# A change to a kernel

A Trainium2 kernel in Tile. Each change is traced through the code before it is run; then its result is given, and at the end why.

## The inputs

From the reference program:

~~~python
D_MODEL = 2048
BATCH = 1
SEQ = 256
DEPTH = 2
N_EVEN = (DEPTH + 1) // 2
N_ODD = DEPTH // 2
SSD_WIDTH = D_MODEL
SSD_HEAD_DIM = 64
SSD_HEADS = SSD_WIDTH // SSD_HEAD_DIM
SSD_GROUPS = 4
SSD_STATE = 128
SSD_CONV = 4
SSD_CHUNK = 256
SSD_CONV_DIM = SSD_WIDTH + 2 * SSD_GROUPS * SSD_STATE
ATT_HEADS = 16
ATT_HEAD_DIM = 128
ATT_WIDTH = ATT_HEADS * ATT_HEAD_DIM
MOBA_BLOCK = 256
MOBA_TOPK = 3
MOBA_Q_CHUNK = 64
ROPE_THETA = 500000.0
ROPE_DIM = ATT_HEAD_DIM // 4
_Z_END = SSD_WIDTH
_XBC_END = _Z_END + SSD_CONV_DIM
_DT_END = _XBC_END + SSD_HEADS
_Q_END = _DT_END + ATT_WIDTH
_K_END = _Q_END + ATT_WIDTH
_V_END = _K_END + ATT_WIDTH
IN0_WIDTH = _V_END + ATT_WIDTH
SPLITS0 = (_Z_END, _XBC_END, _DT_END, _Q_END, _K_END, _V_END)
MIX0_WIDTH = SSD_WIDTH + ATT_WIDTH
S5_WIDTH = D_MODEL
S5_GROUP = 16
S5_GROUPS = S5_WIDTH // S5_GROUP
S5_STATE = 64
S5_SCAN_CHUNK = 128
S5_C_STD = 0.5
DEEPNORM_ALPHA = (2 * DEPTH) ** 0.25
DEEPNORM_BETA = (8 * DEPTH) ** -0.25
~~~

The reference program's inputs, by name, type and shape:

~~~text
x: float32 [1, 256, 2048]
in0_w: float32 [1, 2048, 13344]
conv_w: float32 [1, 4, 3072]
conv_b: float32 [1, 3072]
dt_bias: float32 [1, 32]
a_log: float32 [1, 32]
ssd_d: float32 [1, 32]
ssd_norm_g: float32 [1, 2048]
out0_w: float32 [1, 4096, 2048]
in1_w: float32 [1, 2048, 4096]
s5_lam_re: float32 [1, 128, 64]
s5_lam_im: float32 [1, 128, 64]
s5_log_dt: float32 [1, 128]
s5_b_re: float32 [1, 128, 64, 16]
s5_b_im: float32 [1, 128, 64, 16]
s5_c_re: float32 [1, 128, 16, 64]
s5_c_im: float32 [1, 128, 16, 64]
s5_d: float32 [1, 2048]
glu_w: float32 [1, 2048, 4096]
out1_w: float32 [1, 2048, 2048]
ln_g: float32 [2, 2048]
ln_b: float32 [2, 2048]
~~~

## The kernel

This version passes the check below. Parts that the changes do not touch are left out, as marked.

~~~python
import math
from collections import deque
from contextlib import ExitStack
import numpy as np
import concourse.bass as bass
from concourse import mybir
F32 = mybir.dt.float32
F32R = mybir.dt.float32r
AF = mybir.ActivationFunctionType
OP = mybir.AluOpType
PSUM = bass.MemoryType.PSUM
DRAM = bass.MemoryType.DRAM
P = 128
S = 256
D = 2048
KT = D // P
UK = 2
CU = KT // UK
ALPHA = 4.0 ** 0.25
NKEEP = 6
WARM0 = 70
WARM1 = 60
EPS = 1e-5
NEG = -1e30
SCALE = 128.0 ** -0.5
MAGIC = 12582912.0
# ... lines 27 to 29 left out
PI_LIM = 3.1415925
SLOT = np.array([[8 * (q // 4) + 4 * (q % 2) + 2 * ((q // 2 % 2) ^ h) + q // 2 % 2 for q in range(64)] for h in range(2)])
GORDER = [16 * h + p + 8 * i for h in range(8) for p in range(8) for i in range(2)]
class Pair(list):
    def __init__(self, both, parts):
        super().__init__(parts)
        self.both = both
CONST = {}
PARAM = {}
def _fields(table, spec):
    at = 0
    for name, n in spec:
        table[name] = (at, at + n)
        at += n
    return at
NCONST = _fields(CONST, [("ident", 128), ("causal", 256), ("tril", 128), ("shift", 384),
                         ("kmask", 16), ("sgn", 2), ("rope", 256), ("sel", 32)])
NPARAM = _fields(PARAM, [("convw", 96), ("convb", 24), ("normg", 16), ("ln0g", 16), ("ln0b", 16),
                         ("ssdd", 32), ("dtb", 1), ("alog", 1), ("s5d", 64)])
def _constants():
    c = np.zeros((P, NCONST), np.float32)
    def put(name, a):
        lo, hi = CONST[name]
        c[: a.shape[0], lo:hi] = a.reshape(a.shape[0], -1)
# ... lines 54 to 73 left out
    put("sel", np.tile(np.eye(32, dtype=np.float32), (2, 1)))
    return c
def _chunk(w):
    k, n = w.shape
    return w.reshape(k // (UK * P), UK, P, n // 512, 512).transpose(3, 0, 2, 1, 4).reshape(-1, P, UK * 512)
# ... lines 79 to 108 left out
    def put(name, m):
        lo, hi = PARAM[name]
        pr[: m.shape[0], lo:hi] = m.reshape(m.shape[0], -1)
# ... lines 112 to 120 left out
    def two(m):
        m = np.broadcast_to(m, (128, 64))[GORDER]
        dup = np.concatenate([m.T, m.T], 0)
        pair = m[SLOT].transpose(0, 2, 1).reshape(P, 64)
        return np.concatenate([dup, pair, pair], 1)
# ... lines 126 to 138 left out
def trunk(tc, io, out):
    nc = tc.nc
    V, A, G, T = nc.vector, nc.scalar, nc.gpsimd, nc.tensor
    count = [0]
    def nm(s):
        count[0] += 1
        return f"{s}_{count[0]}"
    with ExitStack() as top:
        enter = top.enter_context
        cst = enter(tc.tile_pool(name="cst", bufs=1))
        slot = enter(tc.tile_pool(name="slot", bufs=1))
        st = enter(tc.tile_pool(name="st", bufs=4))
        main = enter(tc.tile_pool(name="main", bufs=1, space=PSUM))
        dram = enter(tc.tile_pool(name="dram", bufs=1, space=DRAM))
        ct = cst.tile([P, NCONST], F32, name="consts")
        pt = cst.tile([P, NPARAM], F32, name="params")
        def C(name):
            lo, hi = CONST[name]
            return ct[:, lo:hi]
        def PR(name):
            lo, hi = PARAM[name]
            return pt[:, lo:hi]
        ident = C("ident")
        def aux():
            return auxp.tile([P, 512], F32, tag="aux", name=nm("aux"))
        def big(tag, shape, dt=F32):
            return slot.tile(shape, dt, tag=tag, name=nm(tag))
        units = []
        for name in ("wi0", "wo0", "wi1", "wglu", "wo1"):
            units += [io[name][i] for i in range(io[name].shape[0])]
        ready = {}
        nsplit = [0]
        early = {}
        last = {}
        keep = [None, range(0)]
        def split_to(i):
            while nsplit[0] <= min(i, len(units) - 1):
                n = nsplit[0]
                if n in early:
                    early.pop(n)()
                raw = st.tile([P, UK, 512], F32, tag="raw", name=nm("raw"))
                if n == 0:
                    wh = st.tile([P, UK, 512], F32R, tag="wh", name=nm("wh"))
                    wl = st.tile([P, UK, 512], F32R, tag="wl", name=nm("wl"))
                    for k in range(UK):
                        xpart(k)
                        nc.sync.dma_start(raw[:, k, :], units[n][:, k * 512 : k * 512 + 512])
                        A.activation(wh[:, k, :], raw[:, k, :], AF.Copy)
                        V.tensor_tensor(wl[:, k, :], raw[:, k, :], wh[:, k, :].bitcast(F32), op=OP.subtract)
                    ready[n] = (wh, wl)
                    nsplit[0] += 1
                    continue
                nc.sync.dma_start(raw.rearrange("p k n -> p (k n)"), units[n])
                pool, th, tl = (keep[0], f"wh{n % 8}", f"wl{n % 8}") if n in keep[1] else (st, "wh", "wl")
                wh = pool.tile([P, UK, 512], F32R, tag=th, name=nm("wh"))
                last["a"] = A.activation(wh, raw, AF.Copy)
                wl = pool.tile([P, UK, 512], F32R, tag=tl, name=nm("wl"))
                last["v"] = V.tensor_tensor(wl, raw, wh.bitcast(F32), op=OP.subtract)
                ready[n] = (wh, wl)
                nsplit[0] += 1
        jobs = deque()
        back = deque()
        goal = [0, 0.0]
        unit = [0]
        turnno = [0]
        def pump(left):
            n = -(-len(jobs) // max(left, 1))
            for _ in range(n):
                jobs.popleft()()
            if back:
                goal[1] += len(back) / max(goal[0] - unit[0], 1)
            while back and goal[1] >= 1.0:
                back.popleft()()
                goal[1] -= 1.0
        def drain():
            while jobs:
                jobs.popleft()()
        def finish():
            while back:
                back.popleft()()
            goal[1] = 0.0
        def banks():
            turnno[0] += 1
            both = main.tile([P, 2, 512], F32, tag=f"m{turnno[0] % 2}", name=nm("main"))
            return Pair(both, [both[:, o, :] for o in range(2)])
        def xmm(ps, o, wpair, j, hk, start, stop):
            (xh, xl), k = hk
            wh, wl = wpair
            sl = slice(o * P, o * P + P)
            for i, (l, r) in enumerate(((xh, wh), (xh, wl), (xl, wh))):
                T.matmul(ps[o], l[:, k, sl], r[:, j, :], start=start and i == 0, stop=stop and i == 2)
        def wmm(ps, u, nu, hl, wpair):
            pv = [p.rearrange("p (f n) -> p f n", n=S) for p in ps]
            wh, wl = wpair
            steps = [(j, o) for j in range(UK) for o in range(4)]
            if u == nu - 1:
                steps = [(j, o) for o in range(4) for j in range(UK)]
            for j, o in steps:
                first, end = u == 0 and j == 0, u == nu - 1 and j == UK - 1
                (xh, xl), k = hl(u * UK + j)
                sl = slice(o * P, o * P + P)
                for i, (l, r) in enumerate(((wh, xh), (wh, xl), (wl, xh))):
                    T.matmul(pv[o // 2][:, o % 2, :], l[:, j, sl], r[:, k, :],
                             start=first and i == 0 and o % 2 == 0, stop=end and i == 2 and o % 2 == 1,
                             skip_group_check=True)
        def product(kind, hl, nu=CU, prelude=None):
            ps = banks()
            for u in range(nu):
                if prelude:
                    prelude(u)
                split_to(unit[0] + 3)
                wpair = ready.pop(unit[0])
                if kind == "w":
                    wmm(ps, u, nu, hl, wpair)
                else:
                    last = u == nu - 1
                    steps = [(j, o) for o in range(2) for j in range(UK)] if last else [(j, o) for j in range(UK) for o in range(2)]
                    for j, o in steps:
                        xmm(ps, o, wpair, j, hl(u * UK + j), u == 0 and j == 0, last and j == UK - 1)
                unit[0] += 1
                pump(nu - 1 - u)
            return ps
        def product_pair(hl, between, after):
            pss = [banks(), banks()]
            for lo, hi in ((0, CU - 2), (CU - 2, CU)):
                for n, ps in enumerate(pss):
                    for u in range(lo, hi):
                        split_to(unit[0] + 3)
                        wpair = ready.pop(unit[0])
                        for j in range(UK):
                            for o in range(2):
                                xmm(ps, o, wpair, j, hl(u * UK + j), u == 0 and j == 0, u == CU - 1 and j == UK - 1)
                        unit[0] += 1
                        pump(hi - 1 - u)
                    if hi == CU:
# ... lines 274 to 276 left out
        def product_apart(hl, nu, nk, after):
            ps = banks()
            for u in range(nu - nk):
                split_to(unit[0] + 3 + u)
                wpair = ready.pop(unit[0])
                for j in range(UK):
                    for o in range(2):
                        xmm(ps, o, wpair, j, hl(u * UK + j), u == 0 and j == 0, False)
                unit[0] += 1
                pump(nu - nk - 1 - u)
            drain()
            base = unit[0]
            for o in range(2):
                for i in range(nk):
# ... lines 291 to 298 left out
            for i in range(nk):
                ready.pop(base + i)
            unit[0] += nk
        def transpose4(dst, srcs):
            for i, s in enumerate(srcs):
                T.transpose(dst[:, i * P : i * P + P], s, ident)
        idle = cst.tile([P, 64], F32R, name="idle")
        G.memset(idle.bitcast(F32), 0.0)
        def warm(n):
            px = aux()
            for i in range(n):
                T.matmul(px[:64, 0:64], idle, idle, start=i == 0, stop=i == n - 1)
        xh = big("A", [P, KT, S], F32R)
        xl = big("B", [P, KT, S], F32R)
        wb = [dram.tile([P, 1792], F32, name=f"wb{b}") for b in range(16)]
        rho = cst.tile([P, 64], F32, name="rho")
        mr0 = cst.tile([P, 2, 4], F32, name="mr0")
        mr1 = cst.tile([P, 2, 4], F32, name="mr1")
        st0 = cst.tile([P, 2, 4, 6], F32, name="st0")
        st1 = cst.tile([P, 2, 4, 6], F32, name="st1")
        ax = enter(ExitStack())
        auxp = ax.enter_context(tc.tile_pool(name="auxp", bufs=4, space=PSUM))
        with ExitStack() as l0:
            wk = l0.enter_context(tc.tile_pool(name="wk", bufs=1))
            pp = l0.enter_context(tc.tile_pool(name="pp", bufs=1))
            def a4(shape, dt=F32):
                return wk.tile(shape, dt, tag="a4", bufs=6, name=nm("a4"))
            def b3(shape):
                return wk.tile(shape, F32, tag="b3", bufs=4, name=nm("b3"))
            def c2(shape):
                return wk.tile(shape, F32, tag="c2", bufs=3, name=nm("c2"))
            def xpiece(i):
                def go():
                    xr = a4([P, UK, S])
                    nc.sync.dma_start(xr, io["xt"][:, UK * i : UK * i + UK, :])
                    ks = slice(UK * i, UK * i + UK)
                    A.activation(xh[:, ks, :], xr, AF.Copy)
                    V.tensor_tensor(xl[:, ks, :], xr, xh[:, ks, :].bitcast(F32), op=OP.subtract)
                    if i == 5:
                        nc.sync.dma_start(ct, io["consts"])
                        nc.sync.dma_start(pt, io["params"])
                return go
            for i in range(1, CU):
                early[i] = xpiece(i)
            def xpart(k):
                xr = a4([P, S])
                nc.sync.dma_start(xr, io["xt"][:, k, :])
                A.activation(xh[:, k, :], xr, AF.Copy)
                V.tensor_tensor(xl[:, k, :], xr, xh[:, k, :].bitcast(F32), op=OP.subtract)
            warm(WARM0)
            def xhl(k):
                return (xh, xl), k
            hdt = {}
            def dt_mm():
                wdt = a4([P, KT, 32])
                nc.sync.dma_start(wdt, io["wdt"])
                wdp = wk.tile([P, KT, 64], F32R, tag="a4", bufs=6, name="wdp")
                A.activation(wdp[:, :, 0:32], wdt, AF.Copy)
                V.tensor_tensor(wdp[:, :, 32:64], wdt, wdp[:, :, 0:32].bitcast(F32), op=OP.subtract)
                pdt = hdt["p"] = aux()[:64, :S]
                for k in range(KT):
                    T.matmul(pdt, wdp[:, k, :], xh[:, k, :], start=k == 0, stop=False, skip_group_check=True)
                    T.matmul(pdt[:32], wdp[:, k, 0:32], xl[:, k, :], start=False, stop=k == KT - 1, skip_group_check=True)
            cumhl = wk.tile([P, S], F32R, name="cumhl")
            sel = cst.tile([P, 32], F32R, name="sel")
            G.memset(cumhl[64:128, :].bitcast(F32), 0.0)
            dts = wk.tile([P, 2, 32], F32, name="dts")
            cums = wk.tile([P, 2, 32], F32, name="cums")
            def dt_jobs():
                h = {}
                def soft1():
                    A.activation(sel, C("sel"), AF.Copy)
                    dw = wk.tile([32, 4, S], F32, tag="a4", bufs=6, name="dw")
                    ew = wk.tile([32, 4, S], F32, tag="a4", bufs=6, name="ew")
                    h["d"] = [dw[:, i, :] for i in range(4)]
                    h["e"] = [ew[:, i, :] for i in range(4)]
                    sx, na, e, r = h["d"]
                    A.activation(na, hdt["p"][32:64, :], AF.Copy)
                    V.scalar_tensor_tensor(sx, hdt["p"][0:32, :], PR("dtb")[:32, :], na, op0=OP.add, op1=OP.add)
                    V.scalar_tensor_tensor(na, sx, -1.0, sx, op0=OP.mult, op1=OP.min)
                    A.activation(e, na, AF.Exp)
                    V.tensor_scalar(r, e, 2.0, None, op0=OP.add)
                    V.reciprocal(r, r)
                def soft2():
                    sx, na, e, r = h["d"]
                    u, w2, pl, dtv = h["e"]
                    G.tensor_tensor(u, e, r, op=OP.mult)
                    G.tensor_tensor(w2, u, u, op=OP.mult)
                    G.tensor_scalar(pl, w2, 1.0 / 17, None, op0=OP.mult)
                    for k in range(7, 4, -1):
                        G.tensor_scalar(pl, pl, 1.0 / (2 * k + 1), None, op0=OP.add)
                        G.tensor_tensor(pl, pl, w2, op=OP.mult)
                def soft3():
                    u, w2, pl, dtv = h["e"]
                    for k in range(4, -1, -1):
                        G.tensor_scalar(pl, pl, 1.0 / (2 * k + 1), None, op0=OP.add)
                        G.tensor_tensor(pl, pl, w2 if k else u, op=OP.mult)
                def soft4():
                    sx, na, e, r = h["d"]
                    u, w2, pl, dtv = h["e"]
                    V.tensor_scalar(sx, sx, 0.0, None, op0=OP.max)
                    V.scalar_tensor_tensor(dtv, pl, 2.0, sx, op0=OP.mult, op1=OP.add)
                    ea = wk.tile([32, 1], F32, name="ea")
                    A.activation(ea, PR("alog")[:32, :], AF.Exp)
                    V.tensor_scalar(na, dtv, ea, -1.0, op0=OP.mult, op1=OP.mult)
                    V.memset(e, 1.0)
                    V.tensor_tensor_scan(r, e, na, 0.0, op0=OP.mult, op1=OP.add)
                    A.activation(cumhl[0:32, :], r, AF.Copy)
                    V.tensor_tensor(cumhl[32:64, :], r, cumhl[0:32, :].bitcast(F32), op=OP.subtract)
                def turn():
                    sx, na, e, r = h["d"]
                    u, w2, pl, dtv = h["e"]
                    px = aux()
                    for t in range(2):
                        T.transpose(px[:, t * 32 : t * 32 + 32], dtv[:, t * P : t * P + P], ident[:32, :32])
                        T.transpose(px[:, 64 + t * 32 : 96 + t * 32], r[:, t * P : t * P + P], ident[:32, :32])
                    A.activation(dts.rearrange("p t h -> p (t h)"), px[:, 0:64], AF.Copy)
                    A.activation(cums.rearrange("p t h -> p (t h)"), px[:, 64:128], AF.Copy)
                return [soft1, soft2, soft3, soft4, turn]
            cw = PR("convw").rearrange("p (f k) -> p f k", k=4)
# ... lines 419 to 421 left out
                def tap(f):
                    def go():
                        src = ps[f // 2][:, (f % 2) * S : (f % 2) * S + S]
                        A.activation(acc[:, f, :], src, AF.Identity, bias=cb[:, ft + f : ft + f + 1], scale=cw[:, ft + f, 3:4])
                        for k in (2, 1, 0):
                            sh = 3 - k
                            V.scalar_tensor_tensor(acc[:, f, sh:], src[:, : S - sh], cw[:, ft + f, k : k + 1], acc[:, f, sh:],
                                                   op0=OP.mult, op1=OP.add)
                    return go
# ... lines 431 to 444 left out
            def cb_job(g):
                def go():
                    px = aux()
                    T.matmul(px[:, 0:256], bT[:, g, 0:P], cT[:, g, :], start=True, stop=True)
                    T.matmul(px[:, 256:384], bT[:, g, P:S], cT[:, g, P:S], start=True, stop=True)
                    V.tensor_tensor(cbm[:, g, 0:128], px[:, 0:128], C("tril"), op=OP.mult)
                    A.activation(cbm[:, g, 128:256], px[:, 128:256], AF.Copy)
                    V.tensor_tensor(cbm[:, g, 256:384], px[:, 256:384], C("tril"), op=OP.mult)
                return go
# ... lines 454 to 458 left out
            lam = pp.tile([P, 2, 128, 3], F32, name="lam")
            lap = pp.tile([P, 2, 64, 4], F32, name="lap")
            wri = pp.tile([P, 2, 128], F32, name="wri")
            phi = pp.tile([P, 2, 64], F32, name="phi")
            sgn = C("sgn")[:, 0:1]
            nsg = C("sgn")[:, 1:2]
            def trig_job():
# ... lines 466 to 475 left out
                V.tensor_scalar(kk, th, 1.0 / (2 * math.pi), MAGIC, op0=OP.mult, op1=OP.add)
                V.tensor_scalar(kk, kk, MAGIC, None, op0=OP.subtract)
                for cc in (PI_C1, PI_C2, PI_C3):
                    V.scalar_tensor_tensor(th, kk, -cc, th, op0=OP.mult, op1=OP.add)
                V.tensor_scalar(th, th, PI_LIM, -PI_LIM, op0=OP.min, op1=OP.max)
                A.activation(sn, th, AF.Sin)
                A.activation(sh, th, AF.Sin, scale=0.5)
# ... lines 483 to 490 left out
            def table_job():
# ... lines 492 to 495 left out
                V.tensor_tensor(em, em, co, op=OP.mult)
                V.tensor_tensor(em, em, sh, op=OP.subtract)
                li = sh
                V.tensor_tensor(li, ex, sn, op=OP.mult)
# ... lines 500 to 510 left out
                V.tensor_tensor(th, em, im, op=OP.mult)
                V.tensor_tensor(wi, wi, th, op=OP.subtract)
                V.scalar_tensor_tensor(wi, wi, sgn, t0, op0=OP.mult, op1=OP.mult)
                V.tensor_copy(lam[:, 0, :, 0], lr)
# ... lines 515 to 549 left out
            def block_jobs(b):
                h = {}
                gs = slice(8 * b, 8 * b + 8)
                def bars():
                    bc = h["bc"] = pp.tile([P, 4, 8, 16], F32, tag="bc", name=nm("bc"))
                    nc.sync.dma_start(bc.rearrange("p a g m -> p (a g m)"), io["s5bc"][b].rearrange("p a g m -> p (a g m)"))
                    bb = h["bb"] = pp.tile([P, 3, 8, 16], F32, tag="bb", name=nm("bb"))
                    tm = pp.tile([P, 512], F32, tag="tm", name=nm("tm"))
# ... lines 558 to 567 left out
                def lk(i, k):
                    return lam[:, i, gs, k - 1].unsqueeze(2).to_broadcast([P, 8, 16])
                def fk(i):
                    return lap[:, i, 4 * b : 4 * b + 4, :].unsqueeze(2).to_broadcast([P, 4, 16, 4])
                def efs():
                    bc, bb = h["bc"], h["bb"]
                    et = h["et"] = pp.tile([P, 8, 16, 4], F32, tag="et", name=nm("et"))
                    tm = pp.tile([P, 8, 16, 4], F32, tag="tm", name=nm("tm"))
                    ob = h["ob"] = pp.tile([P, 1024], F32, tag="ob", bufs=2, name=nm("ob"))
# ... lines 577 to 582 left out
                    for r in range(2):
                        fv = ob[:, 512 + 256 * r : 768 + 256 * r].rearrange("p (g m t) -> p g m t", g=4, m=16)
                        tm = pp.tile([P, 4, 16, 4], F32, tag="tm", name=nm("tm"))
# ... lines 586 to 588 left out
                def pes():
# ... lines 590 to 600 left out
                    if b % 2 == 0:
                        ktp[0] = pp.tile([P, 8, 16], F32, tag="kt", name=nm("kt"))
# ... lines 603 to 607 left out
                def mts():
                    kf = ktp[0].rearrange("p a m -> p (a m)")
                    pm = aux()
                    om = pp.tile([P, 512], F32, tag="om", name=nm("om"))
                    for j in range(3):
                        T.matmul(pm[:, j * 128 : j * 128 + 128], C("shift")[:, j * P : j * P + P], kf, start=True, stop=True)
                    mv = om.rearrange("p (k t) -> p t k", t=4)
                    V.tensor_copy(mv[:, 3, :], kf)
                    for j in range(3):
                        A.activation(mv[:, 2 - j, :], pm[:, j * 128 : j * 128 + 128], AF.Copy)
                    for i in range(2):
                        nc.gpsimd.dma_start(wb[b - 1 + i][:, 1024:1280], om[:, 256 * i : 256 * i + 256])
# ... lines 620 to 623 left out
            def xs_jobs(ps, j):
                xT = a4([P, 4, S])
                conv_jobs(ps, 8 + 4 * j, xT)
                def back(t):
                    def go():
                        px = aux()
                        transpose4(px, [xT[:, f, t * P : t * P + P] for f in range(4)])
                        A.activation(xs[:, t, 512 * j : 512 * j + 512], px, AF.Copy)
                    return go
                while held:
                    jobs.append(held.popleft())
                held.extend([back(0), back(1)])
# ... lines 636 to 640 left out
            ssq = wk.tile([P, S], F32, name="ssq")
            ones = wk.tile([P, P], F32, name="ones")
# ... lines 643 to 648 left out
                def bcast():
                    d["px"] = aux()
                    for i, h in heads:
                        T.matmul(d["px"][:, i * 256 : i * 256 + 256], sel[:, h : h + 1].to_broadcast([P, P]), cumhl, start=True, stop=True)
                def decay():
                    df = d["df"] = b3([P, 2, 384])
                    for i, h in heads:
                        pc = d["px"][:, i * 256 : i * 256 + 256]
                        A.activation(df[:, i, 0:256], pc, AF.Relu, bias=cums[:, 0, h : h + 1], scale=-1.0)
                        A.activation(df[:, i, 256:384], pc[:, 128:256], AF.Relu, bias=cums[:, 1, h : h + 1], scale=-1.0)
                    A.activation(df, df, AF.Exp, scale=-1.0)
                def weigh():
                    df = d["df"]
                    for i, h in heads:
                        V.scalar_tensor_tensor(df[:, i, 0:256], df[:, i, 0:256], dts[:, 0, h : h + 1], cbm[:, g, 0:256],
                                               op0=OP.mult, op1=OP.mult)
                        V.scalar_tensor_tensor(df[:, i, 256:384], df[:, i, 256:384], dts[:, 1, h : h + 1], cbm[:, g, 256:384],
                                               op0=OP.mult, op1=OP.mult)
                        dg = df[:, i, :].rearrange("p (b n) -> p b n", b=3)[:, 0:3:2, :]
                        V.scalar_tensor_tensor(dg, ident.unsqueeze(1).to_broadcast([P, 2, P]), PR("ssdd")[:, h : h + 1], dg,
                                               op0=OP.mult, op1=OP.add)
                def apply():
                    if k % 2 == 0:
                        pairy[0] = aux()
                    y = d["y"] = pairy[0]
                    df = d["df"]
                    yp = y[:, (k % 2) * S : (k % 2) * S + S]
                    for i, h in heads:
                        xc = slice(64 * h, 64 * h + 64)
                        yo = yp[64 * i : 64 * i + 64, :]
                        T.matmul(yo, xs[:, 0, xc], df[:, i, 0:256], start=True, stop=False)
                        T.matmul(yo[:, 128:256], xs[:, 1, xc], df[:, i, 256:384], start=False, stop=True)
                def comb():
                    if k % 2 == 1:
                        sv = sz[:, k - 1 : k + 1, :].rearrange("p f n -> p (f n)")
                        V.tensor_tensor(sv, d["y"], sv, op=OP.mult)
                        jk = c2([P, 2, S])
                        A.activation(jk.rearrange("p f n -> p (f n)"), sv, AF.Square)
                        for f in range(2):
                            G.tensor_tensor(ssq, ssq, jk[:, f, :], op=OP.add)
                return [bcast, decay, weigh, apply, comb]
            pairy = [None]
            def skewed(lists):
                n = max(len(x) for x in lists)
                out = []
                for t in range(len(lists) + n - 1):
                    fs = [lists[t - s][s] for s in range(n - 1, -1, -1) if 0 <= t - s < len(lists) and s < len(lists[t - s])]
                    out.append(lambda fs=fs: [f() for f in fs])
                return out
            def rms_job():
                px = aux()[:, 0:S]
                T.matmul(px, ones, ssq, start=True, stop=True)
                V.tensor_scalar(ssq, px, 1.0 / D, EPS, op0=OP.mult, op1=OP.add)
                A.activation(ssq, ssq, AF.Sqrt)
                V.reciprocal(ssq, ssq)
            def scale_job(f):
                def go():
                    for ft in (f, f + 1):
                        V.scalar_tensor_tensor(sz[:, ft, :], sz[:, ft, :], PR("normg")[:, ft : ft + 1], ssq, op0=OP.mult, op1=OP.mult)
                return go
# ... lines 709 to 720 left out
            def rope_jobs(ps, dst):
                def rot(i):
                    def go():
                        pv = ps[i].rearrange("p (f n) -> p f n", n=S)
                        q = dst[:, 2 * i : 2 * i + 2, :]
                        tm = b3([64, 2, S])
                        A.activation(q[64:128], pv[64:128], AF.Copy)
                        V.tensor_tensor(q[0:64], pv[0:64], cosb, op=OP.mult)
                        V.tensor_tensor(tm[0:32], pv[32:64], sinb[32:64], op=OP.mult)
                        V.tensor_tensor(tm[32:64], pv[0:32], sinb[0:32], op=OP.mult)
                        G.tensor_tensor(q[0:64], q[0:64], tm, op=OP.add)
                    return go
                jobs.extend([rot(0), rot(1)])
            def attn_jobs(g, qT, kT, v, sg):
                for hp in range(2):
                    hold = {}
                    def score(i, hp=hp, hold=hold):
                        def go():
                            h = 2 * hp + i
                            if i == 0:
                                hold["sn"] = b3([P, 2, 384])
                                hold["mx"] = wk.tile([P, 4], F32, tag="mx", bufs=2, name=nm("mx"))
                                hold["sm"] = wk.tile([P, 4], F32, tag="sm", bufs=2, name=nm("sm"))
# ... lines 744 to 748 left out
                            V.tensor_tensor_reduce(out=sn[:, i, 0:128], in0=px[:, 0:128], in1=C("causal")[:, 128:256], scale=-SCALE,
                                                   scalar=-NEG, op0=OP.add, op1=OP.min, accum_out=m0)
                            V.tensor_tensor_reduce(out=sn[:, i, 128:384], in0=px[:, 128:384], in1=C("causal"), scale=-SCALE,
                                                   scalar=-NEG, op0=OP.add, op1=OP.min, accum_out=m1)
                            A.activation(sn[:, i, 0:128], sn[:, i, 0:128], AF.Exp, scale=-1.0, bias=m0, accum_out=sm[:, 2 * i : 2 * i + 1])
                            A.activation(sn[:, i, 128:384], sn[:, i, 128:384], AF.Exp, scale=-1.0, bias=m1,
                                         accum_out=sm[:, 2 * i + 1 : 2 * i + 2])
                        return go
                    def turn(i, hp=hp, hold=hold):
                        def go():
                            sn = hold["sn"]
                            if i == 0:
                                hold["pT"] = b3([P, 2, 384])
                            sm = hold["sm"][:, 2 * i : 2 * i + 2]
                            V.reciprocal(sm, sm)
                            V.tensor_scalar(sn[:, i, 0:128], sn[:, i, 0:128], sm[:, 0:1], None, op0=OP.mult)
                            V.tensor_scalar(sn[:, i, 128:384], sn[:, i, 128:384], sm[:, 1:2], None, op0=OP.mult)
                            px = aux()
                            transpose4(px, [sn[:, i, n * P : n * P + P] for n in range(3)])
                            A.activation(hold["pT"][:, i, :], px[:, 0:384], AF.Copy)
                        return go
                    def pv(hp=hp, hold=hold):
# ... lines 771 to 784 left out
                        V.tensor_tensor(sv, px.rearrange("p (i n) -> p i n", i=2), sv, op=OP.mult)
                        A.activation(ybh[:, f : f + 2, :], sv, AF.Copy)
                        V.tensor_tensor(ybl[:, f : f + 2, :], sv, ybh[:, f : f + 2, :].bitcast(F32), op=OP.subtract)
                    jobs.extend([score(0), score(1), turn(0), turn(1), pv])
            for g in range(4):
# ... lines 790 to 796 left out
                v = a4([P, 2, 512])
                jobs.extend([lambda ps=ps, v=v, t=t: A.activation(v[:, t, :], ps[t], AF.Copy) for t in range(2)])
                if g == 0:
                    finish()
                    back.append(rms_job)
                    back.extend([scale_job(2 * f) for f in range(8)])
                    for b in range(16):
                        back.extend(block_jobs(b))
                    goal[0] = unit[0] + 13 * CU + 6 * CU
                ps = product("w", xhl)
                sg = a4([P, 4, S])
# ... lines 808 to 812 left out
            def ya_job(i):
                def go():
                    fs = slice(4 * i, 4 * i + 4)
                    A.activation(yah[:, fs, :], sz[:, fs, :], AF.Copy)
                    V.tensor_tensor(yal[:, fs, :], sz[:, fs, :], yah[:, fs, :].bitcast(F32), op=OP.subtract)
                return go
            for i in range(4):
                jobs.insert(3 * i, ya_job(i))
            def mixhl(k):
                if k < 12:
                    return (yb["h"], yb["l"]), k
                if k < 28:
                    return (yah, yal), k - 12
                return (yb["h"], yb["l"]), k - 16
            def tailhl(k):
                return ((yb["h"], yb["l"]), k) if k < 16 else ((yah, yal), k - 16)
            x1 = {}
            def res0(xr, ps, j, ts):
                t0, t1 = ts[0], ts[-1] + 1
                nc.sync.dma_start(xr[:, t0:t1, :], io["xn"][j][:, t0:t1, :])
                for t in ts:
                    dst = x1[0][:, t, 512 * j : 512 * j + 512]
                    V.scalar_tensor_tensor(dst, xr[:, t, :], ALPHA, ps[t], op0=OP.mult, op1=OP.add)
                    V.bn_stats(st0[:, t, j, :], dst)
# ... lines 837 to 845 left out
        def lnrow(i):
            return io["lnr"][i : i + 1, :].to_broadcast([P, D])
        def norm_stats(stt, mr, t):
            V.bn_aggr(mr[:, t, 0:2], stt[:, t, :, :].rearrange("p a b -> p (a b)"))
            V.tensor_scalar(mr[:, t, 2:3], mr[:, t, 1:2], EPS, None, op0=OP.add)
            A.activation(mr[:, t, 2:3], mr[:, t, 2:3], AF.Sqrt)
            return lambda: V.reciprocal(mr[:, t, 2:3], mr[:, t, 2:3])
        with ExitStack() as lt:
            tp = lt.enter_context(tc.tile_pool(name="tp", bufs=1))
            keep[0], keep[1] = tp, range(unit[0] + 2 * CU - NKEEP, unit[0] + 2 * CU)
            rows = [tp.tile([P, D], F32, name=f"row{i}") for i in range(2)]
            for i in range(2):
                nc.sync.dma_start(rows[i], lnrow(i))
            jobs.append(lambda ps=ps: res0(tp.tile([P, 2, 512], F32, tag="xr", name="xr2"), ps, 2, (0, 1)))
# ... lines 860 to 862 left out
            def step(t, i, stats=None):
# ... lines 864 to 867 left out
                xv = x1n[:, t, sl]
                with ExitStack() as pin:
                    if tail:
                        pin.enter_context(tc.issue_after(tail["v"].ins))
                    V.scalar_tensor_tensor(xv, xv, mr0[:, t, 0:1], rows[0][:, sl], op0=OP.subtract, op1=OP.mult)
                    if stats:
                        stats()
# ... lines 875 to 878 left out
                pv = px.rearrange("p (f c s) -> p f s c", f=4, s=4)
                fs = slice(4 * i, 4 * i + 4)
                hv = x1t["h"][:, fs, :].rearrange("p f (s c) -> p f s c", s=4)[:, :, :, 32 * t : 32 * t + 32]
                lv = x1t["l"][:, fs, :].rearrange("p f (s c) -> p f s c", s=4)[:, :, :, 32 * t : 32 * t + 32]
                A.activation(hv, pv, AF.Copy)
                low = V.tensor_tensor(lv, pv, hv.bitcast(F32), op=OP.subtract)
                if (t, i) in ((0, 1), (1, 0)):
                    tail["v"] = low
            def after0(ps, t):
                def first():
                    with ExitStack() as pin:
                        if tail:
                            pin.enter_context(tc.issue_after(tail["v"].ins))
                        res0(tp.tile([P, 2, 512], F32, tag="xr", name=nm("xr")), ps, 3, (t,))
                    step(t, 0, norm_stats(st0, mr0, t))
                jobs.append(first)
                if t == 0:
                    jobs.append(lambda: step(0, 1))
# ... lines 897 to 900 left out
            def x1hl(k):
                return (x1t["h"], x1t["l"]), k
# ... lines 903 to 905 left out
        with ExitStack() as l1:
            wk = l1.enter_context(tc.tile_pool(name="wk1", bufs=2))
            sp = l1.enter_context(tc.tile_pool(name="sp", bufs=1, space=PSUM))
            def w1(tag, shape, bufs=2, dt=F32):
                return wk.tile(shape, dt, tag=tag, bufs=bufs, name=nm(tag))
            ud = [dram.tile([32, 64, 64], F32, name=f"ud{j}") for j in range(4)]
            yd = [dram.tile([32, 64, 64], F32, name=f"yd{j}") for j in range(4)]
            y5 = {}
            def u_store(ps, j):
                ut = w1("ut", [P, 4, S], 1)
                for i in range(2):
                    A.activation(ut[:, 2 * i : 2 * i + 2, :].rearrange("p f n -> p (f n)"), ps[i], AF.Copy)
                nc.gpsimd.dma_start(ud[j].rearrange("g a c -> (g a c)").rearrange("(f p t) -> p f t", p=P, t=S), ut)
            um = {}
            def u_load(hh):
                j, h = hh // 2, hh % 2
                u = um[hh] = w1("um", [P, 12, 64], 3)
                for i in range(2):
                    src = ud[j][16 * h + 8 * i : 16 * h + 8 * i + 8].rearrange("q a c -> a q c")
                    at = 64 * (1 - i)
                    nc.gpsimd.dma_start(u[64 * i : 64 * i + 64, 0:8, :], src)
                    nc.gpsimd.dma_start(u[at : at + 64, 8:12, :], src[:, 1::2, :])
            steps = {}
            def at(t, f):
                steps.setdefault(t, []).append(f)
            ysd = {}
            def ssm(b):
# ... lines 933 to 935 left out
                def load():
                    wt = d["w"] = w1("wt", [P, 1792], 4)
                    nc.gpsimd.dma_start(wt, wb[b])
                    ph = wt[:, 1280:1792].rearrange("p (a n) -> p a n", a=2)
                    d["cos"] = ph[:, 0, :].unsqueeze(1).to_broadcast([P, 2, 256])
                    d["sin"] = ph[:, 1, :].unsqueeze(1).to_broadcast([P, 2, 256])
                def table():
                    rt = d["rt"] = w1("rt", [P, 4, 64])
                    G.memset(rt[:, :, 0:1], 0.0)
                    G.tensor_copy(rt[:, :, 1:], rho[:, 4 * b : 4 * b + 4].unsqueeze(2).to_broadcast([P, 4, 63]))
                def enc():
                    px = d["x"] = sp.tile([P, 2, 512], F32, tag="enc", name=nm("enc"))
                    wt, u = d["w"], um[b // 2]
                    for q in range(2):
                        for r in range(2):
                            for e, i, at in tiles:
                                a = 2 * q + e
                                T.matmul(px[64 * at : 64 * at + 64, i, r * 128 + q * 64 : r * 128 + q * 64 + 64],
                                         wt[64 * i : 64 * i + 64, a * P + 64 * r : a * P + 64 * r + 64],
                                         u[64 * i : 64 * i + 64, 4 * b2 + a, :], start=True, stop=True)
                def turned(src):
                    p1, p2 = w1("p1", [P, 2, 256]), w1("p2", [P, 2, 256])
                    for p, t in ((p1, d["cos"]), (p2, d["sin"])):
                        if src is None:
                            t4 = t.rearrange("p r (i n) -> p r i n", i=2)
                            sv = d["x"][:, :, 0:256].rearrange("p i (r n) -> p r i n", r=2)
                            V.tensor_tensor(p.rearrange("p r (i n) -> p r i n", i=2), sv, t4, op=OP.mult)
                        else:
                            V.tensor_tensor(p, src, t, op=OP.mult)
                    return p1, p2
                def rec1():
                    p1, p2 = turned(None)
                    V.tensor_tensor(p1[:, 0], p1[:, 0], p2[:, 1], op=OP.add)
                    V.tensor_tensor(p1[:, 1], p1[:, 1], p2[:, 0], op=OP.subtract)
                    d["p"] = p1
                def rec2():
                    rt = d["rt"].rearrange("p a c -> p (a c)")
                    gt = d["g"] = w1("gt", [P, 2, 256])
                    for r in range(2):
                        V.tensor_tensor_scan(gt[:, r, :], rt, d["p"][:, r, :], 0.0, op0=OP.mult, op1=OP.add)
                    p1, p2 = turned(gt)
                    V.tensor_tensor(gt[:, 0], p1[:, 0], p2[:, 1], op=OP.subtract)
                    V.scalar_tensor_tensor(gt[:, 1], p1[:, 1], -1.0, p2[:, 0], op0=OP.mult, op1=OP.subtract)
                def dec():
                    wt, u, gt = d["w"], um[b // 2], d["g"]
                    py = d["y"] = sp.tile([P, 2, 512], F32, tag="dec", name=nm("dec"))
# ... lines 982 to 989 left out
                                    T.matmul(o, wt[rows, 1024 + 64 * a : 1088 + 64 * a], rhs, start=True, stop=False)
                                else:
                                    k = 512 + 256 * (part - 1) + 64 * (2 * i + q)
                                    n = 64 * (2 * i + q)
                                    T.matmul(o[:, 1:64], wt[rows, k : k + 64], gt[rows, part - 1, n : n + 63], start=False, stop=part == 2)
                def act():
                    if b2 == 0:
                        ysd[0] = w1("ys", [P, 2, 4, 64], 1)
                    ys = ysd[0]
                    A.activation(ys[:, :, 2 * b2 : 2 * b2 + 2, :], d["y"][:, :, 0:128].rearrange("p i (q c) -> p i q c", c=64),
                                 AF.Gelu_apprx_tanh)
                    if b2 == 1:
                        dst = yd[j][16 * h : 16 * h + 16].rearrange("(i q e) a c -> e a i q c", i=2, e=2)
                        for i in range(2):
                            nc.gpsimd.dma_start(dst[0, :, i], ys[0:64, i])
                            nc.gpsimd.dma_start(dst[1, :, 1 - i], ys[64:128, i])
                t = 2 * b
                at(t + 4, act)
                at(t + 3, dec)
                at(t + 2, rec2)
                at(t + 1, rec1)
                at(t, enc)
                at(t - 1, table)
                at(t - 2, load)
            def y_load(j):
                y5[j] = w1("ut", [P, 4, S], 1)
                nc.gpsimd.dma_start(y5[j], yd[j].rearrange("g a c -> (g a c)").rearrange("(f p t) -> p f t", p=P, t=S))
            def y_split(j):
                if j == 0:
                    y5["h"] = big("A", [P, KT, S], F32R)
                    y5["l"] = big("B", [P, KT, S], F32R)
                yt = y5[j]
                fs = slice(4 * j, 4 * j + 4)
                with tc.issue_after(last["a"].ins), tc.issue_after(last["v"].ins):
                    A.activation(y5["h"][:, fs, :], yt, AF.Copy)
                    V.tensor_tensor(y5["l"][:, fs, :], yt, y5["h"][:, fs, :].bitcast(F32), op=OP.subtract)
            for b in range(16):
                ssm(b)
                if b % 2 == 0:
                    at(2 * b - 2, lambda b=b: u_load(b // 2))
                if b % 4 == 3:
                    at(2 * b + 6, lambda b=b: y_load(b // 4))
                    at(2 * b + 8, lambda b=b: y_split(b // 4))
            sg1 = wk.tile([P, 2, D], F32, tag="sg1", bufs=1, name="sg1")
            for j in range(8):
                ps = product("w" if j < 4 else "x", x1hl) if j else first1
                if j < 4:
                    jobs.append(lambda ps=ps, j=j: u_store(ps, j))
                else:
                    jobs.append(lambda ps=ps, j=j: A.activation(sg1[:, :, 512 * j - 2048 : 512 * j - 1536], ps.both, AF.Silu))
                if j == 0:
                    back.extend([lambda fs=fs: [f() for f in fs] for t, fs in sorted(steps.items())])
                    goal[0] = unit[0] + 7*CU+10
            def y5hl(k):
                return (y5["h"], y5["l"]), k
            y2h = big("C", [P, KT, S], F32R)
            y2l = big("F", [P, KT, S], F32R)
            def glu_jobs(ps, j):
                d = {}
                def gate():
                    sb = w1("gt", [P, 2, 256])
                    A.activation(sb, ps.both[:, :, 256:512], AF.Sigmoid)
                    t1 = d["t"] = w1("p1", [P, 2, 256])
                    V.tensor_tensor(t1, ps.both[:, :, 0:256], sb, op=OP.mult)
                    V.tensor_tensor(t1, t1, sg1[:, :, 256 * j : 256 * j + 256], op=OP.mult)
                def turn():
                    px = sp.tile([P, 2, 512], F32, tag=("enc", "dec")[j % 2], name=nm("turn"))[:, 0, :]
                    transpose4(px, [d["t"][:, o, f * P : f * P + P] for f in range(2) for o in range(2)])
                    pv = px.rearrange("p (f s c) -> p f s c", f=2, s=4)
                    ho, lo = (y[:, 2 * j : 2 * j + 2, :].rearrange("p f (c s) -> p f s c", s=4) for y in (y2h, y2l))
                    A.activation(ho, pv, AF.Copy)
                    V.tensor_tensor(lo, pv, ho.bitcast(F32), op=OP.subtract)
                rest = lambda: None
                jobs.extend([gate, rest, rest, turn])
            def y2hl(k):
                return (y2h, y2l), k
# ... lines 1066 to 1070 left out
        with ExitStack() as l2:
            tp = l2.enter_context(tc.tile_pool(name="tp2", bufs=1))
            keep[0], keep[1] = tp, range(unit[0] + 2 * CU, unit[0] + 3 * CU)
            gb1 = big("A", [P, 2, D])
            nc.gpsimd.dma_start(gb1[:, 0, :], lnrow(2))
            nc.gpsimd.dma_start(gb1[:, 1, :], lnrow(3))
            def res1(ps, j, t):
                dst = x1[:, t, 512 * j : 512 * j + 512]
                V.scalar_tensor_tensor(dst, dst, ALPHA, ps[t], op0=OP.mult, op1=OP.add)
                V.bn_stats(st1[:, t, j, :], dst)
            for j in range(3):
                ps = product("x", y2hl, prelude=lambda u: split_to(unit[0] + 3 + u) if j == 2 else None) if j else first2
                for t in range(2):
                    jobs.append(lambda ps=ps, j=j, t=t: res1(ps, j, t))
            def after1(ps, t):
                def first():
                    res1(ps, 3, t)
                    norm_stats(st1, mr1, t)()
                    V.scalar_tensor_tensor(mr1[:, t, 3:4], mr1[:, t, 0:1], -1.0, mr1[:, t, 2:3], op0=OP.mult, op1=OP.mult)
                def piece(i):
                    def go():
                        sl = slice(576 * i, min(576 * i + 576, D))
                        xv = x1[:, t, sl]
                        if i == 3:
                            A.activation(xv, xv, AF.Identity, bias=mr1[:, t, 3:4], scale=mr1[:, t, 2:3])
                            G.tensor_tensor(xv, xv, gb1[:, 0, sl], op=OP.mult)
                            G.tensor_tensor(xv, xv, gb1[:, 1, sl], op=OP.add)
                        else:
                            V.scalar_tensor_tensor(xv, xv, mr1[:, t, 0:1], gb1[:, 0, sl], op0=OP.subtract, op1=OP.mult)
                            V.scalar_tensor_tensor(xv, xv, mr1[:, t, 2:3], gb1[:, 1, sl], op0=OP.mult, op1=OP.add)
                        (nc.sync if i % 2 else nc.scalar).dma_start(out[t * P : t * P + P, sl], xv)
# ... lines 1102 to 1106 left out
def kernel(**inputs):
    import concourse.bacc as _bacc
    import concourse.tile as _tile
    from concourse.bass_utils import run_bass_kernel_spmd as _run
    nc = _bacc.Bacc("TRN2", target_bir_lowering=False, num_devices=1)
    arrays, io = {}, {}
    for name, a in _layout(inputs).items():
        arrays[f"in_{name}"] = np.ascontiguousarray(a)
        io[name] = nc.dram_tensor(f"in_{name}", a.shape, mybir.dt.from_np(a.dtype), kind="ExternalInput").ap()
    out = nc.dram_tensor("out_x", (S, D), F32, kind="ExternalOutput").ap()
    with _tile.TileContext(nc, schedule_with_timeline_sim=True) as tc:
        trunk(tc, io, out)
    r = _run(nc, [arrays], core_ids=[0])
    return r.results[0]["out_x"].reshape(1, S, D)
~~~

## The check

Each version is built for the chip and then run in the instruction-level simulator with its race detector on. The run must end, and the outputs must be finite and agree with the reference within bounds. A version can fail by a data race, a semaphore race, a deadlock, NaN or inf, wrong values, a read of memory that it has not written, or a refusal by the build. The simulator fills memory that was never written with NaN and refuses most reads of bytes that still belong to an earlier tile. Tile gives a tile its slot at its first write; tiles of one tag take their slots in the order in which the code first writes them, while other ready work may be reordered; a deadlock over slots is found when the kernel is built. The race detector takes semaphore waits and drains, with what follows from them, as order. Queue order serves between TensorE's matmuls and transposes, except in the row-tile case below; on another engine it does not order a compute instruction's write after an earlier compute instruction's read, whatever the distance. It also counts as data races, when nothing orders them, two engines on one PSUM bank and 32-partition quadrant, reads included; two matmuls from different row tiles of one tiling mode into one bank and quadrant; and two Pool instructions in which different Q7 cores both read or both write the same 16 partitions, the cores being counted from each operand's start partition. A wait on an engine's compute instruction covers its earlier compute instructions. Most reads of SBUF or PSUM bytes last written under another tensor's name are refused, padding included.

## Change 1, to the kernel above

~~~diff
--- before.py
+++ after.py
@@ -169,7 +169,7 @@
         ready = {}
         nsplit = [0]
         early = {}
-        last = {}
+        splits = {}
         keep = [None, range(0)]
         def split_to(i):
             while nsplit[0] <= min(i, len(units) - 1):
@@ -191,9 +191,9 @@
                 nc.sync.dma_start(raw.rearrange("p k n -> p (k n)"), units[n])
                 pool, th, tl = (keep[0], f"wh{n % 8}", f"wl{n % 8}") if n in keep[1] else (st, "wh", "wl")
                 wh = pool.tile([P, UK, 512], F32R, tag=th, name=nm("wh"))
-                last["a"] = A.activation(wh, raw, AF.Copy)
+                high = A.activation(wh, raw, AF.Copy)
                 wl = pool.tile([P, UK, 512], F32R, tag=tl, name=nm("wl"))
-                last["v"] = V.tensor_tensor(wl, raw, wh.bitcast(F32), op=OP.subtract)
+                splits[n] = (high, V.tensor_tensor(wl, raw, wh.bitcast(F32), op=OP.subtract))
                 ready[n] = (wh, wl)
                 nsplit[0] += 1
         jobs = deque()
@@ -201,21 +201,26 @@
         goal = [0, 0.0]
         unit = [0]
         turnno = [0]
+        def run(job):
+            with ExitStack() as pin:
+                for ins in splits.get(min(unit[0] + 2, nsplit[0] - 1), ()):
+                    pin.enter_context(tc.issue_after(ins.ins))
+                job()
         def pump(left):
             n = -(-len(jobs) // max(left, 1))
             for _ in range(n):
-                jobs.popleft()()
+                run(jobs.popleft())
             if back:
                 goal[1] += len(back) / max(goal[0] - unit[0], 1)
             while back and goal[1] >= 1.0:
-                back.popleft()()
+                run(back.popleft())
                 goal[1] -= 1.0
         def drain():
             while jobs:
-                jobs.popleft()()
+                run(jobs.popleft())
         def finish():
             while back:
-                back.popleft()()
+                run(back.popleft())
             goal[1] = 0.0
         def banks():
             turnno[0] += 1
@@ -1020,9 +1025,8 @@
                     y5["l"] = big("B", [P, KT, S], F32R)
                 yt = y5[j]
                 fs = slice(4 * j, 4 * j + 4)
-                with tc.issue_after(last["a"].ins), tc.issue_after(last["v"].ins):
-                    A.activation(y5["h"][:, fs, :], yt, AF.Copy)
-                    V.tensor_tensor(y5["l"][:, fs, :], yt, y5["h"][:, fs, :].bitcast(F32), op=OP.subtract)
+                A.activation(y5["h"][:, fs, :], yt, AF.Copy)
+                V.tensor_tensor(y5["l"][:, fs, :], yt, y5["h"][:, fs, :].bitcast(F32), op=OP.subtract)
             for b in range(16):
                 ssm(b)
                 if b % 2 == 0:
~~~

### Trace

1. The diff, in order.
   - `last = {}` becomes `splits = {}`, a Python table only.
   - In `split_to`, the ACT copy that writes `wh` is kept as `high`. The DVE subtract that writes `wl` is stored with it in `splits[n]`. Operands, tags (`raw`, `wh`, `wl`, or `wh{n % 8}`/`wl{n % 8}`) and shapes stay.
   - New `run(job)` opens `tc.issue_after` on both instructions of unit `min(unit[0] + 2, nsplit[0] - 1)` and calls the job.
   - `pump`, `drain` and `finish` call through `run`.
   - `y_split` loses its own pins on `last["a"]`, `last["v"]`.
   No tile, bank, access pattern or slot count changes. Only NoSync edges on ACT and DVE are added or moved.

2. Names. The outer `last` is read in the printed code only in `split_to` and `y_split`, both changed. `last = u == nu - 1` in `product` is a local bool, bound before its reads in the "x" branch; the "w" branch does not read it. Some of `product_pair` and `product_apart` is left out, so a reader there cannot be excluded. `run` collides with nothing printed in `trunk`; `kernel` uses `_run`.

3. Can the lookup fail? Unit 0 takes the `n == 0` branch and stores no entry, but `.get(..., ())` covers that. First pump: `split_to(3)` made `nsplit[0]` 4, then `unit[0]` is 1, so the key is min(3, 3) = 3, which is present. At the end `nsplit[0] - 1` is the last unit, also present. Each entry is a pair whose members have `.ins`, the attribute used before. The loop enters two contexts, like the old `with` line.

4. Does a data order vanish with the two pins in `y_split`? Those pins were NoSync edges, issue order only. The write of `y5["h"]` depends on `yt` through the `y_load` DMA, and the DVE subtract reads `y5["h"]` and `yt`. Tile derives waits from these accesses, and slot release of tags A and B covers earlier tenants. `y_split` also still runs inside a `back` entry, so it receives `run`'s pins. No wait goes missing.

5. The real question is a cycle: a job is pinned behind split m on ACT or DVE; split m needs a free `wh`/`wl` slot in `st` (`bufs=4`), which the matmuls of unit m-4 release. Could those matmuls need the job?
   Ordinary product: before unit u, `split_to(u + 3)`. After it `unit[0]` = u+1, so m = u+3. That split takes the slot of u-1, whose matmuls are written earlier than the job. `raw` of m takes the slot of `raw` m-4, released by split m-4, also earlier. Every new edge points back in the code's order, and so does the slot wait. Trips u = 0 (m = 3, a fresh slot), u = 4 (m = 7, slot of 3) and u = 7 (m = 10, slot of 6) all hold.

6. `product_apart` splits further ahead: `split_to(unit[0] + 3 + u)` reaches base+3+2u. The kept range is `unit[0] + 2 * CU - NKEEP` onward, base+10 to base+15, assuming this call has nu = 16 (MIX0 is 4096 wide, 32 k-tiles, two per unit).
   At u = 3 it writes splits up to base+9, and that one wants the slot of base+5, whose matmuls are written only at u = 5. A job pinned to the newest split would sit behind matmuls not yet written. `run` does not take the newest: `unit[0]` is base+4, so the key is min(base+6, base+9) = base+6. That needs base+2, already written. The `+ 2` cap closes this.

7. Later trips of the same loop. At u = 9 `split_to` reaches base+21. Units 16 to 19 use the `st` slots of 6 to 9, because the six kept units have their own tags in `tp`. Units 20 and 21 need the matmuls of 16 and 17, which belong to the next product and need the layer norm output produced by `step` jobs. Pinning a `step` job to base+21 would close a ring: job, split 21, matmul 17, job.
   The `drain()` there has `unit[0]` = base+10, so the key is base+12, a kept unit with its own slot. While the tail runs, `unit[0]` still does not pass base+16 until `unit[0] += nk`; even then the key is base+18, which needs the matmul of base+8. In the next product, after unit 16, the key is 19; after 17 it is 20, which needs matmul 16, already written. No ring on the printed lines; parts of `product_apart` and `step` are left out.

8. `product_pair`: `split_to(unit[0] + 3)`, then `unit[0] += 1`, then `pump`. Same distance as step 5. Lines 274 to 276 are left out.

9. Layer 1 output, j = 2: the prelude gives `split_to(unit[0] + 3 + u)`. With K the first kept unit, u = 2 starts at K-6 and splits through K-1, which needs the slot of K-5, written at u = 3. The pump after it has `unit[0]` = K-5 and pins to K-3, needing K-7, already written. From K on, eight kept units have eight distinct tags, since `n % 8` over eight in a row is distinct. Their `wh`/`wl` slots wait for no matmul in that product. Final jobs clamp to the last unit, which is kept too.

10. Do kept splits wait for old pool memory that a pinned job must release? The `tp` tiles overlay closed pools `wk` and `pp`. When `keep` is set, splits reach only about `unit[0] + 2`, while the kept ranges start at +10 and +16. In this kernel the jobs that touch closed-pool tiles are written before the close, so their pins are to earlier `st` splits. Direction is again backward.

11. Main banks `m0`/`m1`, one slot each: jobs that read product n are all popped by a pump or a `drain()` before product n+2 writes that tag. The pins delay those reads only behind split unit+2, which depends on no bank of product n+2. ACT against DVE on a bank stays under Tile's bank tracking. The matmul order and start flags are not altered.

12. Nested pins: `step` and `after0` open `tc.issue_after(tail["v"].ins)` inside `run`. Both targets are earlier DVE instructions than the body, so the added edges remain acyclic. DMAs a job issues from SP or the Pool queue get no edge from an ACT or DVE target, and transposes on TensorE get none. `nc.scalar.dma_start` of the output may be pinned on ACT, behind a final split already written.

13. Values and space: no arithmetic changes, no tile is added, and every read keeps its writer and name. An activation function may be interleaved differently with others, but table loads are placed for the final order by the compiler.

14. Weighing. The riskiest new relation is a layer norm job pinned on ACT or DVE while splits run up to base+21. It is closed by `min(unit[0] + 2, nsplit[0] - 1)`, which keeps the target at a split whose slot comes from matmuls already written. What remains is a hidden reader of `last` or an unseen job path. The forecast is a pass, with a slot deadlock as the main alternative.

Verdict before the run: it passes the check (chance of passing: 86 in 100).

### Result

The version passed the check.

## Why change 1 passed

A near version deadlocked:

~~~text
DeadlockException: Deadlock detected!
Tile xr_1260_9729 (needed by I-9730, InstDMACopy from kernel.py::837) is waiting for a slot of tag 'xr' of pool 'tp' (bufs=1); all of that tag's slots are held by xr_1254_9604.
Tile wh_1249_9546 (needed by I-9547, InstActivation from kernel.py::194) is waiting for a slot of tag 'wh' of pool 'st' (bufs=4); all of that tag's slots are held by wh_1237_9498, wh_1240_9504, wh_1243_9522, wh_1246_9528.
Tile raw_1274_9924 (needed by I-9925, InstDMACopy from kernel.py::191) is waiting for a slot of tag 'raw' of pool 'st' (bufs=4); all of that tag's slots are held by raw_1248_9544, raw_1251_9550, raw_1266_9846, raw_1269_9876.
[cut]
~~~

From that version to this one:

~~~diff
--- before.py
+++ after.py
@@ -170,5 +170,5 @@
         nsplit = [0]
         early = {}
-        last = {}
+        splits = {}
         keep = [None, range(0)]
         def split_to(i):
@@ -192,7 +192,7 @@
                 pool, th, tl = (keep[0], f"wh{n % 8}", f"wl{n % 8}") if n in keep[1] else (st, "wh", "wl")
                 wh = pool.tile([P, UK, 512], F32R, tag=th, name=nm("wh"))
-                last["a"] = A.activation(wh, raw, AF.Copy)
+                high = A.activation(wh, raw, AF.Copy)
                 wl = pool.tile([P, UK, 512], F32R, tag=tl, name=nm("wl"))
-                last["v"] = V.tensor_tensor(wl, raw, wh.bitcast(F32), op=OP.subtract)
+                splits[n] = (high, V.tensor_tensor(wl, raw, wh.bitcast(F32), op=OP.subtract))
                 ready[n] = (wh, wl)
                 nsplit[0] += 1
@@ -204,5 +204,5 @@
         def run(job):
             with ExitStack() as pin:
-                for ins in last.values():
+                for ins in splits.get(min(unit[0] + 2, nsplit[0] - 1), ()):
                     pin.enter_context(tc.issue_after(ins.ins))
                 job()
~~~

The place most likely to break was the tail of `product_apart` in layer 0. `split_to(unit[0] + 3 + u)` reaches base+21 at u = 9, where base is `unit[0]` at the start of the call, as in the trace, not the variable `base` that the code sets after the loop. With base+10 to base+15 kept in `tp`, units 16 to 19 fill the four `wh` slots. Unit 20 must therefore wait for the matmuls of unit 16, which need the layer norm output of the `first` and `step` jobs.

The near version pinned every job to `last.values()`, the newest split. Its message fits this ring: `wh_1249_9546` waits while `wh_1237` to `wh_1246` are held, and `raw_1248` and `raw_1251` are splits that cannot finish. By the name counter these are likely units 20 and 21. `xr_1254_9604` then stays held, likely because its DVE reader sits behind split 21, so `xr_1260_9729` waits.

The passing line, `splits.get(min(unit[0] + 2, nsplit[0] - 1), ())`, aims at base+12 while `unit[0]` is base+10. That split has its own kept slot and needs no later matmul. In an ordinary product the key is u+3, whose slot comes from u-1. The rule comes from the code and the message: an issue edge must not lead to a split whose slot is freed only by work that needs the pinned job.

On a chip. No chip run of this version is shown, and a pass in the simulator leaves that open.

The trace in hindsight. The forecast was right. Step 7 decided it: it named the ring "job, split 21, matmul 17, job", and the near version's message fits that ring, stuck first at what is likely unit 20 waiting for unit 16. Step 6 supplied the `+ 2` cap. The recounts hold: base+3+2u, key base+12 at the tail, key base+6 at u = 3, and K-3 needing K-7 in step 9. Step 9's "Final jobs clamp to the last unit" rested on a call that is left out: while `unit[0]` stands still in that tail, the key may be an earlier kept unit. Steps 6 to 8 also leaned on unprinted parts of `product_apart`, `product_pair` and `step`. The pass settles the doubt about a hidden reader of `last` on the built paths.

To carry over. When issue edges are added from jobs to prefetch work, find where the prefetch runs furthest ahead, and check whether the slot of the edge's target is freed only by work that needs the pinned job.
